# A change to a kernel

A Trainium2 kernel in Tile for eight cores. Each change is traced through the code before it is run; then its result is given, and at the end why.

## The inputs

From the reference program:

~~~python
D_MODEL = 1024
BATCH = 1
SEQ = 2048
DEPTH = 1
D_MIX = D_MODEL
DN_WIDTH = D_MIX // 2
DN_HEAD_K = 128
DN_HEAD_V = 128
DN_HEADS = DN_WIDTH // DN_HEAD_V
CONV_WIDTH = 4
CHUNK = 64
DF_WIDTH = D_MIX - DN_WIDTH
DF_HEAD_QK = 64
DF_HEAD_V = 2 * DF_HEAD_QK
DF_HEADS = DF_WIDTH // DF_HEAD_V
Q_BLOCK = 128
EPS = 1e-6
DN_QK = DN_HEADS * DN_HEAD_K
DN_V = DN_HEADS * DN_HEAD_V
DF_QK = DF_HEADS * 2 * DF_HEAD_QK
DF_V = DF_HEADS * DF_HEAD_V
COL_SIZES = (DN_QK, DN_QK, DN_V, DN_V, DN_HEADS, DN_HEADS, DF_QK, DF_QK, DF_V, DF_V)
IN_COLS = sum(COL_SIZES)
COL_OFFSETS = tuple(int(o) for o in np.cumsum(COL_SIZES)[:-1])
kernel_name = "hybrid_gdn_diffattn_parallel_heads"
_drawn_inputs = setup_float32
def setup_float32(seed: int = 0) -> dict:
    key = jax.random.key(0)
    ks = jax.random.split(key, 16)
    f32 = jnp.float32
    x = jax.random.normal(ks[0], (BATCH, SEQ, D_MODEL), f32)
    norm_gain = 1.0 + 0.05 * jax.random.normal(ks[1], (DEPTH, D_MODEL), f32)
    w_in = jax.random.normal(ks[2], (DEPTH, D_MODEL, IN_COLS), f32) * D_MODEL ** -0.5
    conv_w = jax.random.normal(ks[3], (DEPTH, CONV_WIDTH, DN_QK * 2 + DN_V), f32) * CONV_WIDTH ** -0.5
    a_log = jnp.log(jax.random.uniform(ks[4], (DEPTH, DN_HEADS), f32, 1.0, 16.0))
    dt = jnp.exp(jax.random.uniform(ks[5], (DEPTH, DN_HEADS), f32,
                                    math.log(1e-3), math.log(1e-1)))
    dt_bias = dt + jnp.log(-jnp.expm1(-dt))
    dn_out_gain = 1.0 + 0.05 * jax.random.normal(ks[6], (DEPTH, DN_HEAD_V), f32)
    q_gain = 1.0 + 0.05 * jax.random.normal(ks[7], (DEPTH, DF_HEAD_QK), f32)
    k_gain = 1.0 + 0.05 * jax.random.normal(ks[8], (DEPTH, DF_HEAD_QK), f32)
    lambda_q1 = 0.1 * jax.random.normal(ks[9], (DEPTH, DF_HEAD_QK), f32)
    lambda_k1 = 0.1 * jax.random.normal(ks[10], (DEPTH, DF_HEAD_QK), f32)
    lambda_q2 = 0.1 * jax.random.normal(ks[11], (DEPTH, DF_HEAD_QK), f32)
    lambda_k2 = 0.1 * jax.random.normal(ks[12], (DEPTH, DF_HEAD_QK), f32)
    df_out_gain = 1.0 + 0.05 * jax.random.normal(ks[13], (DEPTH, DF_HEAD_V), f32)
    w_out = jax.random.normal(ks[14], (DEPTH, D_MIX, D_MODEL), f32) * D_MIX ** -0.5
    return {"x": x, "norm_gain": norm_gain, "w_in": w_in, "conv_w": conv_w,
            "a_log": a_log, "dt_bias": dt_bias, "dn_out_gain": dn_out_gain,
            "q_gain": q_gain, "k_gain": k_gain, "lambda_q1": lambda_q1,
            "lambda_k1": lambda_k1, "lambda_q2": lambda_q2, "lambda_k2": lambda_k2,
            "df_out_gain": df_out_gain, "w_out": w_out}
def setup_float32(seed=0):
    import zlib
    import numpy as np
    out = dict(_drawn_inputs(seed))
    spreads = {}
    factors = {'dn_out_gain': 2.958,
     'q_gain': 3.467,
     'k_gain': 3.811,
     'lambda_q1': 27.087,
     'lambda_k1': 40.67,
     'lambda_k2': 27.496,
     'df_out_gain': 3.69,
     'lambda_q2': 8.0}
    for name, (base, spread) in spreads.items():
        noise = np.random.default_rng([zlib.crc32(name.encode()), seed]).standard_normal(out[name].shape)
        drawn = base * np.exp(spread * noise) if base else spread * noise
        out[name] = __import__('jax').numpy.asarray(drawn.astype(out[name].dtype))
    for name, factor in factors.items():
        out[name] = (out[name] * factor).astype(out[name].dtype)
    return out
def setup_inputs():
    return {k: jnp.asarray(v).astype(jnp.bfloat16) for k, v in setup_float32(0).items()}
~~~

## The kernel

This version passes the check below.

~~~python
import numpy as np
import ml_dtypes
from concourse import mybir, bass
from concourse.libnrt import PhysicalAddress, get_dma_mask_from_physical, logical_to_physical_core_id
BF = mybir.dt.bfloat16
F32 = mybir.dt.float32
ACTF = mybir.ActivationFunctionType
ALU = mybir.AluOpType
AX = mybir.AxisListType
NEG = -30000.0
EPS = 1e-6
NB = 8
def input_shard_spec():
    return {}
def _engines(ps, pd, taken, n):
    free = get_dma_mask_from_physical(ps, pd) & ~taken
    mine = [e for e in range(16) if free >> e & 1][:n]
    assert len(mine) == n
    return sum(1 << e for e in mine)
def p2p(tc, outs, fn, inc):
    with tc.collective(replica_groups=[list(range(8))], shared_outs=outs, sems=2) as tcc:
        passed = tcc.remote_sem_update_broadcast(tcc.sems[1]).ins
        for arm in tc.SwitchCoreId([mybir.EngineType.Pool], n=512):
            lg = arm.logical
            base, rank = lg - lg % 8, lg % 8
            taken = 0
            tr = []
            for dr, dst, src, n in sorted(fn(rank), key=lambda t: t[0] // 4 == rank // 4):
                pa = PhysicalAddress.from_phys(
                    logical_to_physical_core_id(base + dr, arm.node_id_4 & 1, trn_type="TRN2"))
                m = _engines(arm.pa.phys, pa.phys, taken, n)
                taken |= m
                tr.append(bass.RemoteDMATransfer(
                    dma_engine_mask=m, srcs=[src],
                    dsts=[bass.Dst(dst, rid=pa.rid, pnc=pa.pnc, write_sem=tcc.sems[0].sem)],
                    alu_op=bass.HOSTGEN_ALU_COPY))
            if tr:
                tcc.remote_dma_fused(tr)
            if inc(rank):
                tcc.wait_inc(tcc.sems[0], inc(rank), acquire=outs)
        tcc.wait_inc(tcc.sems[1], passed.remote_sem_inc(), acquire=outs)
def gather(tc, outs, pieces):
    with tc.collective(replica_groups=[list(range(8))], shared_outs=outs, sems=len(pieces) + 1) as tcc:
        passed = tcc.remote_sem_update_broadcast(tcc.sems[-1]).ins
        for arm in tc.SwitchCoreId([mybir.EngineType.Pool], n=512):
            lg = arm.logical
            rank = lg % 8
            pa = PhysicalAddress.from_phys(
                logical_to_physical_core_id(lg - rank, arm.node_id_4 & 1, trn_type="TRN2"))
            m = _engines(arm.pa.phys, pa.phys, 0, 8)
            for sem, f in zip(tcc.sems, pieces):
                dst, src = f(rank)
                tcc.remote_dma_fused([bass.RemoteDMATransfer(
                    dma_engine_mask=m, srcs=[src], dsts=[bass.Dst(dst, rid=pa.rid, pnc=pa.pnc, write_sem=sem.sem)],
                    alu_op=bass.HOSTGEN_ALU_COPY)])
            if rank == 0:
                for sem, o in zip(tcc.sems, outs):
                    tcc.wait_inc(sem, 64, acquire=[o])
        tcc.wait_inc(tcc.sems[-1], passed.remote_sem_inc(), acquire=outs)
def kernel(tc, ins, outs):
    nc = tc.nc
    out = outs[0]
    V, S, G, T, SY = nc.vector, nc.scalar, nc.gpsimd, nc.tensor, nc.sync
    pid = nc.sync.partition_id()
    s_r = pid % 2
    h_r = pid // 2
    i = np.arange(128)
    ident = np.eye(128)
    linc = (i[:, None] <= i[None, :]).astype(np.float32)
    mneg = np.where(i[:, None] > i[None, :], NEG, 0.0)
    mnegT = mneg.T
    ones = np.ones((128, 128))
    lv = [((i[:, None] < i[None, :]) & (i[:, None] >> (l + 1) == i[None, :] >> (l + 1))
           & (i[:, None] >> l != i[None, :] >> l)).astype(np.float32) for l in range(7)]
    cb = np.concatenate([ident, linc, mneg, mnegT, ones] + lv, axis=1).astype(ml_dtypes.bfloat16)
    NCB = cb.shape[1]
    cb_d = nc.inline_tensor(cb, name="cb_tab")
    sel = np.array([[[r % 2, 1 - r % 2, NEG * (1 - r % 2), 0.0]] for r in range(8)], dtype=np.float32)
    sel_d = nc.inline_tensor(sel, name="sel_tab")
    with tc.sbuf_pool(name="per", bufs=1) as per, tc.sbuf_pool(name="wk", bufs=3) as wk, \
            tc.psum_pool(name="pp", bufs=1) as pp:
        def pA(shape, dt=F32, tag="A"):
            return pp.tile(shape, dt, tag=tag, name=tag, bufs=1 if tag[:3] == "acc" else 2)
        def bc(ap, n):
            return ap.unsqueeze(2).to_broadcast([ap.shape[0], ap.shape[1], n])
        def bcm(ap, n):
            return ap.unsqueeze(1).to_broadcast([ap.shape[0], n, ap.shape[1]])
        x = ins["x"]
        wv = ins["w_in"][0].rearrange("(k p) c -> p k c", p=128)
        xT = per.tile([128, 8, NB, 144], BF, name="xT", tag="b1")
        wt = per.tile([128, 8, 642], BF, name="wt", tag="b7")
        wc = per.tile([128, 8, 384], BF, name="wc", tag="b3")
        xvt = x[0].rearrange("(j two t) d -> two j t d", two=2, t=128)
        def ld_x(j):
            SY.dma_start_transpose(out=xT[:, :, j, 16:144], in_=xvt[bass.ds(s_r, 1), j].squeeze(0))
        def ld_w(dst, off):
            SY.dma_start(out=dst, in_=wv[:, :, bass.ds(h_r * 128 + off, 128)])
        cbt = per.tile([128, NCB], BF, name="cbt")
        S.dma_start(out=cbt[:], in_=cb_d[:, :])
        IDN, LINC, MNEG, MNEGT, ONES = [cbt[:, 128 * k:128 * k + 128] for k in range(5)]
        LV = [cbt[:, 128 * (5 + k):128 * (6 + k)] for k in range(7)]
        gain = per.tile([128, 8], BF, name="gain")
        S.dma_start(out=gain[:], in_=ins["norm_gain"][0].rearrange("(k p) -> p k", p=128), allow_slow_non_contiguous=True)
        for j in range(3):
            ld_x(j)
        xh = per.tile([24, 1024], BF, name="xh", tag="c5")
        xv2 = x[0, 128:1920].rearrange("(j two t) d -> two j t d", two=2, t=128)
        SY.dma_start(out=xh[0:3, :], in_=x[0, 125:128, :])
        SY.dma_start(out=xh[3:24, :], in_=xv2[bass.ds(s_r, 1), :, 125:128, :].squeeze(0))
        selt = per.tile([128, 4], F32, name="selt")
        SY.dma_start(out=selt[:], in_=sel_d[bass.ds(pid, 1), 0, :].to_broadcast([128, 4]))
        ld_w(wc[:, :, 0:128], 0)
        ld_w(wc[:, :, 128:256], 512)
        ld_w(wc[:, :, 256:384], 1024)
        for j in range(3, 8):
            ld_x(j)
        ld_w(wt[:, :, 512:640], 1536)
        for k in range(4):
            ld_w(wt[:, :, 128 * k:128 * k + 128], 2056 + 512 * k)
        ba8 = per.tile([128, 8, 8], BF, name="ba8")
        S.dma_start(out=ba8[:], in_=wv[:, :, 2048:2056])
        cwt = per.tile([128, 3, 4], BF, name="cwt")
        h_a = nc.scalar.partition_id() // 2
        cwv = ins["conv_w"][0].rearrange("w (g c) -> c g w", g=3)
        for g in range(3):
            S.dma_start(out=cwt[:, g, :], in_=cwv[bass.ds(h_a * 128, 128), g, :], allow_slow_non_contiguous=True)
        small = per.tile([128, 2], BF, name="small")
        S.dma_start(out=small[:, 0:1], in_=ins["a_log"][0:1, bass.ds(h_a, 1)].to_broadcast([128, 1]))
        S.dma_start(out=small[:, 1:2], in_=ins["dt_bias"][0:1, bass.ds(h_a, 1)].to_broadcast([128, 1]))
        lamt = per.tile([128, 4, 64], BF, name="lamt")
        for k, nm in enumerate(["lambda_q1", "lambda_k1", "lambda_q2", "lambda_k2"]):
            G.dma_start(out=lamt[:, k, :], in_=ins[nm][0:1, :].to_broadcast([128, 64]))
        ogain = per.tile([128, 2], BF, name="ogain")
        G.dma_start(out=ogain[:, 0:1], in_=ins["dn_out_gain"][0].unsqueeze(1), allow_slow_non_contiguous=True)
        G.dma_start(out=ogain[:, 1:2], in_=ins["df_out_gain"][0].unsqueeze(1), allow_slow_non_contiguous=True)
        qkg = per.tile([64, 2], BF, name="qkg")
        G.dma_start(out=qkg[:, 0:1], in_=ins["q_gain"][0].unsqueeze(1), allow_slow_non_contiguous=True)
        G.dma_start(out=qkg[:, 1:2], in_=ins["k_gain"][0].unsqueeze(1), allow_slow_non_contiguous=True)
        ga = [per.tile([128, 2, 8, 256], F32, name=f"ga{i}") for i in range(2)]
        for i in range(2):
            G.memset(ga[i][:], 0.0)
        ga = [[t[:, n].bitcast(BF) for n in range(2)] for t in ga]
        hreg = nc.vector.partition_id() // 2
        wo = per.tile([128, 8, 1024], BF, name="wo")
        SY.dma_start(out=wo[:], in_=ins["w_out"][0].rearrange("(k p) c -> p k c", p=128))
        xr = per.tile([128, 2, 1024], BF, name="xr")
        xv3 = x[0].rearrange("(i b t) d -> b t i d", i=2, t=128)
        SY.dma_start(out=xr[:], in_=xv3[bass.ds(pid, 1)].squeeze(0))
        I32 = mybir.dt.int32
        def rsq(dst, src, n, scale, eps):
            p = src.shape[0]
            sh = [p] + (list(n) if isinstance(n, tuple) else [n])
            t = wk.tile(sh, F32, name="rsa", tag=f"rsa{n}")
            y = wk.tile(sh, I32, name="rsb", tag=f"rsb{n}")
            u = wk.tile(sh, F32, name="rsc", tag=f"rsc{n}")
            V.tensor_scalar(t[:], src, 0.5 * scale, 0.5 * eps if isinstance(eps, float) else eps, ALU.mult, ALU.add)
            V.tensor_scalar(y[:], t[:].bitcast(I32), 1, None, ALU.logical_shift_right)
            V.tensor_scalar(y[:], y[:], -1.0, float(0x5f3759df - 0x400000), ALU.mult, ALU.add)
            yf = y[:].bitcast(F32)
            for it in range(2):
                V.tensor_tensor(u[:], yf, yf, ALU.mult)
                V.tensor_tensor(u[:], u[:], t[:], ALU.mult)
                V.scalar_tensor_tensor(dst if it else yf, u[:], 1.5, yf, ALU.subtract, ALU.mult)
        def fold(t):
            V.tensor_tensor(t, t, bc(gain[:], t.shape[2]), ALU.mult)
        fold(wc[:, :, 0:128])
        fold(wc[:, :, 128:256])
        fold(wc[:, :, 256:384])
        V.tensor_copy(wt[:, :, 640:641], ba8[:, :, bass.ds(hreg, 1)])
        V.tensor_copy(wt[:, :, 641:642], ba8[:, :, bass.ds(hreg + 4, 1)])
        fold(wt[:, :, 512:642])
        dg = per.tile([128, 3, 4, 128], BF, name="dg")
        for g in range(3):
            for w in range(4):
                V.tensor_scalar(dg[:, g, w, :], IDN, cwt[:, g, w:w + 1], None, ALU.mult)
        hs = per.tile([24, 1], F32, name="hs")
        hr = per.tile([24, 1], F32, name="hr")
        V.tensor_scalar(xh[0:3, :], xh[0:3, :], selt[0:3, 0:1], None, ALU.mult)
        pt = pA([128, 8, 24], BF, tag="D")
        for k in range(8):
            T.transpose(pt[:, k, :], xh[:, 128 * k:128 * k + 128], IDN[0:24, 0:24])
        V.tensor_copy(xT[:, :, :, 13:16], pt[:].rearrange("p k (j t) -> p k j t", t=3))
        hj = wk.tile([24, 1024], BF, name="xsq", tag="xsq", bufs=2)
        S.activation(hj[:], xh[:], ACTF.Square, accum_out=hs[:])
        rsq(hr[:], hs[:], 1, 1.0 / 1024, EPS)
        rxb = per.tile([128, NB, 131], F32, name="rxb", tag="c0")
        def spread(dst, r, n):
            d2 = wk.tile([n, 2, n], BF, name="d2", tag=f"d2{n}", bufs=2)
            V.tensor_scalar(d2[:, 0, :], IDN[0:n, 0:n], r, None, ALU.mult)
            V.scalar_tensor_tensor(d2[:, 1, :], IDN[0:n, 0:n], r, d2[:, 0, :], ALU.mult, ALU.subtract)
            p = pA([128, n], tag="S")
            T.matmul(p[:], ONES[0:n, :], d2[:, 0, :], start=True, stop=False)
            T.matmul(p[:], ONES[0:n, :], d2[:, 1, :], start=False, stop=True)
            S.copy(dst, p[:] if n == 128 else p[:].rearrange("p (j t) -> p j t", t=3))
        spread(rxb[:, :, 0:3], hr[:], 24)
        rx = per.tile([128, NB], F32, name="rx")
        ssx = per.tile([128, NB], F32, name="ssx")
        exx2 = per.tile([128, NB], F32, name="exx2")
        for (j0, j1) in ((0, 3), (3, 6), (6, 8)):
            p = pA([128, 4], tag="S")
            for j in range(j0, j1):
                xsq = wk.tile([128, 8, 128], BF, name="xsq", tag="xsq", bufs=2)
                S.activation(xsq[:], xT[:, :, j, 16:144], ACTF.Square)
                for k in range(8):
                    T.matmul(p[:, j - j0:j - j0 + 1], xsq[:, k, :], ONES[:, 0:1], start=k == 0, stop=k == 7)
            V.tensor_copy(ssx[:, j0:j1], p[:, 0:j1 - j0])
            rsq(rx[:, j0:j1], ssx[:, j0:j1], j1 - j0, 1.0 / 1024, EPS)
            for j in range(j0, j1):
                spread(rxb[:, j, 3:131], rx[:, j:j + 1], 128)
        V.tensor_scalar(exx2[:], ssx[:], EPS / 1024, EPS * EPS, ALU.mult, ALU.add)
        pC = per.tile([128, 3, NB, 131], BF, name="pC", tag="b2")
        npc = 0
        for (j0, j1) in ((0, 3), (3, 6), (6, 8)):
            for g in range(3):
                p = pA([128, (j1 - j0), 131], tag=("D", "D", "A", "acc0", "acc1", "A")[npc % 6])
                npc += 1
                for k in range(8):
                    T.matmul(p[:], wc[:, k, 128 * g:128 * g + 128], xT[:, k, j0:j1, 13:144], start=k == 0, stop=k == 7)
                V.tensor_tensor(pC[:, g, j0:j1, :], p[:], rxb[:, j0:j1, :], ALU.mult)
        zs_dn = per.tile([128, NB, 128], BF, name="zs_dn")
        zs_df = per.tile([128, NB, 128], BF, name="zs_df")
        hrx = per.tile([128, NB], F32, name="hrx")
        ba = per.tile([128, 2, NB], F32, name="ba")
        def silu2(dst, p_ap, j):
            th = wk.tile([128, 128], F32, name="th")
            S.activation(th[:], p_ap, ACTF.Tanh, scale=hrx[:, j:j + 1])
            V.scalar_tensor_tensor(dst, th[:], 1.0, p_ap, ALU.add, ALU.mult)
        V.tensor_scalar(hrx[:], rx[:], 0.5, None, ALU.mult)
        for j in range(NB):
            p2 = pA([128, 130])
            for k in range(8):
                T.matmul(p2[:], xT[:, k, j, 16:144], wt[:, k, 512:642], start=k == 0, stop=k == 7)
            V.tensor_scalar(ba[:, :, j], p2[:, 128:130], rx[:, j:j + 1], None, ALU.mult)
            silu2(zs_dn[:, j, :], p2[:, 0:128], j)
        gates = per.tile([128, 2], F32, name="gates")
        S.activation(gates[:, 0:1], small[:, 0:1], ACTF.Exp)
        V.tensor_copy(gates[:, 1:2], small[:, 1:2])
        beta = per.tile([128, NB], F32, name="beta")
        S.activation(beta[:], ba[:, 0, :], ACTF.Tanh, scale=0.5)
        hbeta = per.tile([128, NB], F32, name="hbeta")
        V.tensor_scalar(beta[:], beta[:], 0.5, 0.5, ALU.mult, ALU.add)
        V.tensor_scalar(hbeta[:], beta[:], 0.5, None, ALU.mult)
        av = per.tile([128, NB], F32, name="av")
        V.tensor_scalar(av[:], ba[:, 1, :], gates[:, 1:2], None, ALU.add)
        aab = per.tile([128, NB], F32, name="aab")
        V.scalar_tensor_tensor(aab[:], av[:], -1.0, av[:], ALU.mult, ALU.max)
        ex = per.tile([128, NB], F32, name="ex")
        S.activation(ex[:], aab[:], ACTF.Exp, scale=-1.0)
        lnv = per.tile([128, NB], F32, name="lnv")
        S.activation(lnv[:], ex[:], ACTF.Ln, bias=1.0)
        sp = per.tile([128, NB], F32, name="sp")
        V.scalar_tensor_tensor(sp[:], av[:], 0.0, lnv[:], ALU.max, ALU.add)
        gg = per.tile([128, NB], F32, name="gg")
        V.tensor_scalar(gg[:], sp[:], gates[:, 0:1], -1.0, ALU.mult, ALU.mult)
        g_hi = per.tile([128, NB], BF, name="g_hi")
        g_lo = per.tile([128, NB], BF, name="g_lo")
        V.tensor_copy(g_hi[:], gg[:])
        V.tensor_tensor(g_lo[:], gg[:], g_hi[:], ALU.subtract)
        pg = pA([128, 2, NB], tag="D")
        T.matmul(pg[:, 0, :], LINC, g_hi[:], start=True, stop=False)
        T.matmul(pg[:, 0, :], LINC, g_lo[:], start=False, stop=True)
        T.matmul(pg[:, 1, :], ONES, g_hi[:], start=True, stop=False)
        T.matmul(pg[:, 1, :], ONES, g_lo[:], start=False, stop=True)
        gc = per.tile([128, 2, NB], F32, name="gc")
        V.tensor_copy(gc[:], pg[:])
        ngc = per.tile([128, NB], F32, name="ngc")
        V.tensor_scalar(ngc[:], gc[:, 0, :], -1.0, None, ALU.mult)
        gd = per.tile([128, 3, NB], F32, name="gd")
        V.tensor_copy(gd[:, 0, :], gc[:, 0, :])
        V.tensor_tensor(gd[:, 1, :], gc[:, 1, :], gc[:, 0, :], ALU.subtract)
        V.tensor_copy(gd[:, 2, :], gc[:, 1, :])
        eg = per.tile([128, 3, NB], F32, name="eg")
        S.activation(eg[:], gd[:], ACTF.Exp)
        YB = per.tile([128, NB, 4, 128], BF, name="YB")
        kh = per.tile([128, NB, 128], BF, name="kh", tag="c1")
        kdec = per.tile([128, NB, 128], BF, name="kdec")
        qg = per.tile([128, NB, 128], BF, name="qg")
        rqk = per.tile([128, 2, NB], F32, name="rqk")
        qkT = per.tile([128, NB, 2, 128], BF, name="qkT", tag="b5")
        decT = per.tile([128, NB, 128], BF, name="decT", tag="c2")
        ssy = per.tile([128, 2, NB], F32, name="ssy")
        for j2 in range(NB // 2):
            for j in (2 * j2, 2 * j2 + 1):
                p = pA([128, 3, 128], tag="D")
                for g in range(3):
                    for w in range(4):
                        T.matmul(p[:, g, :], pC[:, g, j, w:w + 128], dg[:, g, w, :], start=w == 0, stop=w == 3)
                th = wk.tile([128, 3, 128], F32, name="th3")
                S.activation(th[:], p[:], ACTF.Tanh, scale=0.5)
                V.scalar_tensor_tensor(YB[:, j, 0:3, :], th[:], 1.0, p[:], ALU.add, ALU.mult)
                jq = wk.tile([128, 128], BF, name="jq")
                for c in range(2):
                    S.activation(jq[:], YB[:, j, c, :], ACTF.Square, accum_out=ssy[:, c, j:j + 1])
                G.tensor_scalar(qg[:, j, :], YB[:, j, 0, :], eg[:, 0, j:j + 1], None, ALU.mult)
                pd = pA([128, 128], tag="acc0")
                T.matmul(pd[:], g_hi[:, j:j + 1].to_broadcast([128, 128]), LINC, start=True, stop=False)
                T.matmul(pd[:], g_lo[:, j:j + 1].to_broadcast([128, 128]), LINC, start=False, stop=False)
                T.matmul(pd[:], IDN, MNEG, start=False, stop=True)
                S.activation(decT[:, j, :], pd[:], ACTF.Exp, bias=ngc[:, j:j + 1])
            js2 = slice(2 * j2, 2 * j2 + 2)
            rsq(rqk[:, :, js2], ssy[:, :, js2], (2, 2), 1.0, 4 * EPS)
            pt = pA([128, 2, 2, 128], BF, tag="acc1")
            for j in (2 * j2, 2 * j2 + 1):
                V.tensor_scalar(kh[:, j, :], YB[:, j, 1, :], rqk[:, 1, j:j + 1], None, ALU.mult)
                V.tensor_scalar(YB[:, j, 3, :], kh[:, j, :], eg[:, 0, j:j + 1], -2.0, ALU.mult, ALU.mult)
                G.tensor_scalar(kdec[:, j, :], kh[:, j, :], eg[:, 1, j:j + 1], None, ALU.mult)
                T.transpose(pt[:, j % 2, 1, :], YB[:, j, 0, :], IDN)
                T.transpose(pt[:, j % 2, 0, :], kh[:, j, :], IDN)
            S.copy(qkT[:, js2], pt[:])
        for k in range(4):
            fold(wt[:, :, 128 * k:128 * k + 128])
        qkgs = per.tile([64, 2], F32, name="qkgs")
        V.tensor_scalar(qkgs[:, 0:1], qkg[:, 0:1], 0.125, None, ALU.mult)
        V.tensor_copy(qkgs[:, 1:2], qkg[:, 1:2])
        KTo = per.tile([128, 2, NB, 128], BF, name="KTo")
        VV = per.tile([128, NB, 130], BF, name="VV")
        VVo = per.tile([128, NB, 130], BF, name="VVo")
        QT = per.tile([128, 2, NB, 128], BF, name="QT")
        KTw = per.tile([128, 2, NB, 128], BF, name="KTw")
        for t in (KTw, KTo, QT):
            G.memset(t[64:128].bitcast(F32), 0.0)
        G.memset(KTw[64:66], 1.0)
        G.memset(KTo[64:66], 1.0)
        G.memset(VV[:, :, 128:130], 1.0)
        for j in range(NB):
            p = pA([128, 512])
            for k in range(8):
                T.matmul(p[:], xT[:, k, j, 16:144], wt[:, k, 0:512], start=k == 0, stop=k == 7)
            if j % 2 == 0:
                qk = wk.tile([128, 2, 4, 64], F32, name="qk", bufs=2)
                ss = wk.tile([128, 2, 4], F32, name="ss")
            S.copy(qk[:, j % 2], p[:, 0:256])
            S.activation(VV[:, j, 0:128], p[:, 256:384], ACTF.Copy, scale=rx[:, j:j + 1])
            silu2(zs_df[:, j, :], p[:, 384:512], j)
            sq = wk.tile([128, 4, 64], F32, name="sq")
            G.tensor_tensor(sq[:], qk[:, j % 2], qk[:, j % 2], ALU.mult)
            V.tensor_reduce(ss[:, j % 2], sq[:], AX.X, ALU.add)
            V.tensor_scalar(ss[:, j % 2], ss[:, j % 2], 1.0 / 64, exx2[:, j:j + 1], ALU.mult, ALU.add)
            if j % 2:
                rr = wk.tile([128, 2, 4], F32, name="rr")
                rsq(rr[:], ss[:], (2, 4), 1.0, 0.0)
                qkn = wk.tile([128, 2, 4, 64], BF, name="qkn", bufs=2)
                V.tensor_tensor(qkn[:].rearrange("p a c d -> p (a c) d"), qk[:].rearrange("p a c d -> p (a c) d"),
                                bc(rr[:].rearrange("p a c -> p (a c)"), 64), ALU.mult)
                pt = pA([64, 2, 4, 128], BF, tag="S")
                for a in range(2):
                    for c in range(4):
                        T.transpose(pt[:, a, c, :], qkn[:, a, c, :], IDN)
                for a in range(2):
                    S.activation(QT[0:64, :, j - 1 + a, :], pt[:, a, 0:2, :], ACTF.Copy, scale=qkgs[:, 0:1])
                    V.tensor_scalar(KTw[0:64, :, j - 1 + a, :], pt[:, a, 2:4, :], qkgs[:, 1:2], None, ALU.mult)
        p2p(tc, [KTo[:], VVo[:]],
            lambda r: [(r ^ 1, KTo[0:64], KTw[0:64], 8), (r ^ 1, VVo[:], VV[:], 8)], lambda r: 16)
        hp = tc.high_priority(offset=600)
        hp.__enter__()
        AT = per.tile([128, NB, 128], BF, name="AT", tag="c3")
        QKT = per.tile([128, NB, 128], BF, name="QKT")
        for j in range(NB):
            p = pA([128, 2, 128], tag="D")
            T.matmul(p[:], qkT[:, j, 0, :], qkT[:, j], start=True, stop=True)
            V.scalar_tensor_tensor(AT[:, j, :], p[:, 0, :], beta[:, j:j + 1], decT[:, j, :], ALU.mult, ALU.mult)
            V.tensor_tensor(QKT[:, j, :], p[:, 1, :], decT[:, j, :], ALU.mult)
        X = per.tile([128, NB, 128], BF, name="X", tag="c4")
        XT = per.tile([128, NB, 128], BF, name="XT")
        for b in range(2):
            js = slice(4 * b, 4 * b + 4)
            bt = wk.tile([128, 4, 128], BF, name="bt")
            V.tensor_tensor(bt[:], AT[:, js], bcm(LV[0], 4), ALU.mult)
            V.tensor_tensor(XT[:, js], bcm(IDN, 4), bt[:], ALU.subtract)
            pt = pA([128, 4, 128], BF, tag="D")
            for i4 in range(4):
                T.transpose(pt[:, i4, :], XT[:, 4 * b + i4, :], IDN)
            S.copy(X[:, js], pt[:])
        for l in range(1, 7):
            for b in range(2):
                js = slice(4 * b, 4 * b + 4)
                bt = wk.tile([128, 4, 128], BF, name="bt")
                V.tensor_tensor(bt[:], AT[:, js], bcm(LV[l], 4), ALU.mult)
                py = pA([128, 4, 128], tag="D")
                for i4 in range(4):
                    T.matmul(py[:, i4, :], bt[:, i4, :], X[:, 4 * b + i4, :], start=True, stop=True)
                yy = wk.tile([128, 4, 128], BF, name="yy")
                S.activation(yy[:], py[:], ACTF.Copy, scale=-1.0)
                if l < 6:
                    px = pA([128, 4, 128], tag="acc0")
                    T.matmul(px[:], IDN, X[:, js], start=True, stop=False, skip_group_check=True)
                    for i4 in range(4):
                        T.matmul(px[:, i4, :], XT[:, 4 * b + i4, :], yy[:, i4, :], start=False, stop=True,
                                 skip_group_check=True)
                pxt = pA([128, 4, 128], tag="acc1")
                for i4 in range(4):
                    T.matmul(pxt[:, i4, :], yy[:, i4, :], XT[:, 4 * b + i4, :], start=True, stop=True)
                if l < 6:
                    S.copy(X[:, js], px[:])
                V.tensor_tensor(XT[:, js], XT[:, js], pxt[:], ALU.add)
        UW = per.tile([128, NB, 256], BF, name="UW", tag="b3")
        MNw = per.tile([128, NB, 256], BF, name="MNw", tag="c0")
        MN = per.tile([128, 2, NB, 256], BF, name="MN", tag="b2")
        PT = per.tile([128, NB, 128], BF, name="PT")
        for j in range(NB):
            p = pA([128, 256], tag="D")
            T.matmul(p[:], XT[:, j, :], YB[:, j, 2:4, :], start=True, stop=True)
            V.tensor_scalar(UW[:, j, :], p[:], hbeta[:, j:j + 1], None, ALU.mult)
            p = pA([128, 256], tag="acc0")
            T.matmul(p[:, 0:128], UW[:, j, 128:256], kdec[:, j, :], start=True, stop=True)
            T.matmul(p[:, 128:256], kdec[:, j, :], UW[:, j, 0:128], start=True, stop=True)
            S.copy(MNw[:, j, :], p[:])
        egl = per.tile([128, 2, NB], F32, name="egl")
        eglw = per.tile([128, NB], F32, name="eglw")
        V.tensor_copy(eglw[:], eg[:, 2, :])
        def mn_send(r):
            s = r % 2
            return [(r, MN[:, s], MNw[:], 4), (r ^ 1, MN[:, s], MNw[:], 4),
                    (r, egl[:, s], eglw[:], 4), (r ^ 1, egl[:, s], eglw[:], 4)]
        p2p(tc, [MN[:], egl[:]], mn_send, lambda r: 16)
        for j in range(NB):
            p = pA([128, 128], tag="acc1")
            T.matmul(p[:], qg[:, j, :], IDN, start=True, stop=False)
            T.matmul(p[:], UW[:, j, 128:256], QKT[:, j, :], start=False, stop=True)
            V.tensor_copy(PT[:, j, :], p[:])
        s_pe = nc.tensor.partition_id() % 2
        Sf = per.tile([128, 128], F32, name="Sf")
        V.memset(Sf[:], 0.0)
        Sp = [per.tile([128, 2, 128], BF, name=f"Sp{j}") for j in range(NB)]
        V.memset(Sp[0][:, 0, :], 0.0)
        def scan_step(n):
            j, sl = n // 2, n % 2
            p = pA([128, 128], tag="D")
            T.matmul(p[:], IDN, MN[:, sl, j, 128:256], start=True, stop=False)
            T.matmul(p[:], MN[:, sl, j, 0:128], Sp[j][:, sl, :], start=False, stop=True)
            V.scalar_tensor_tensor(Sp[(n + 1) // 2][:, (n + 1) % 2, :], Sf[:], egl[:, sl, j:j + 1], p[:], ALU.mult, ALU.add)
            if n < 14:
                V.scalar_tensor_tensor(Sf[:], Sf[:], egl[:, sl, j:j + 1], p[:], ALU.mult, ALU.add)
        mT = [per.tile([128, 4, 2, 128], BF, name=f"mT{i}", tag=("c2", "c3")[i]) for i in range(2)]
        ogs = per.tile([128, 2], F32, name="ogs")
        V.tensor_scalar(ogs[:, 0:1], ogain[:, 0:1], 0.5, None, ALU.mult)
        V.tensor_scalar(ogs[:, 1:2], ogain[:, 1:2], 0.4, None, ALU.mult)
        def gate(o_ap, r_ap, zs, kind, j):
            m = wk.tile([128, 128], BF, name="mx", bufs=8)
            V.scalar_tensor_tensor(m[:], o_ap, r_ap, zs[:, j, :], ALU.mult, ALU.mult)
            return m
        def flip(ms, kind, i):
            pt = pA([128, 4, 128], BF, tag="D")
            for jj, m in enumerate(ms):
                T.transpose(pt[:, jj, :], m[:], IDN)
            S.activation(mT[i][:, :, kind, :], pt[:], ACTF.Copy, scale=ogs[:, kind:kind + 1])
        rqs = per.tile([128, 3, NB], F32, name="rqs")
        V.tensor_scalar(rqs[:, 0, :], rqk[:, 0, :], 128.0 ** -0.5, None, ALU.mult)
        V.scalar_tensor_tensor(rqs[:, 1, :], rqs[:, 0, :], 1.0 / 128, rqs[:, 0, :], ALU.mult, ALU.mult)
        V.tensor_tensor(rqs[:, 2, :], rqs[:, 0, :], rx[:], ALU.mult)
        def dn_out(g):
            p = pA([128, 4, 128], tag="A")
            so = wk.tile([128, 4], F32, name="so")
            for i4 in range(4):
                j = 4 * g + i4
                T.matmul(p[:, i4, :], PT[:, j, :], Sp[j][:, bass.ds(s_pe, 1), :].squeeze(1), start=True, stop=False)
                T.matmul(p[:, i4, :], QKT[:, j, :], UW[:, j, 0:128], start=False, stop=True)
                jk = wk.tile([128, 128], BF, name="jk")
                S.activation(jk[:], p[:, i4, :], ACTF.Square, accum_out=so[:, i4:i4 + 1])
            r = wk.tile([128, 4], F32, name="r1")
            V.tensor_tensor(r[:], so[:], rqs[:, 1, 4 * g:4 * g + 4], ALU.mult)
            rsq(r[:], r[:], 4, 1.0, EPS)
            V.tensor_tensor(r[:], r[:], rqs[:, 2, 4 * g:4 * g + 4], ALU.mult)
            return [gate(p[:, i4, :], r[:, i4:i4 + 1], zs_dn, 0, 4 * g + i4) for i4 in range(4)]
        hp.__exit__(None, None, None)
        lp = per.tile([128, 2, 64], F32, name="lp")
        V.tensor_tensor(lp[:, 0, :], lamt[:, 0, :], lamt[:, 1, :], ALU.mult)
        V.tensor_tensor(lp[:, 1, :], lamt[:, 2, :], lamt[:, 3, :], ALU.mult)
        lsum = per.tile([128, 2], F32, name="lsum")
        V.tensor_reduce(lsum[:], lp[:], AX.X, ALU.add)
        lexp = per.tile([128, 2], F32, name="lexp")
        S.activation(lexp[:], lsum[:], ACTF.Exp)
        lamc = per.tile([128, 6], F32, name="lamc")
        V.scalar_tensor_tensor(lamc[:, 0:1], lexp[:, 1:2], -0.2, lexp[:, 0:1], ALU.add, ALU.subtract)
        V.scalar_tensor_tensor(lamc[:, 1:2], lamc[:, 0:1], -1.0, lamc[:, 0:1], ALU.mult, ALU.max)
        V.tensor_scalar(lamc[:, 1:2], lamc[:, 1:2], 1.0, None, ALU.max)
        V.reciprocal(lamc[:, 2:3], lamc[:, 1:2])
        V.tensor_tensor(lamc[:, 3:4], lamc[:, 0:1], lamc[:, 2:3], ALU.mult)
        V.scalar_tensor_tensor(lamc[:, 4:5], lamc[:, 2:3], 0.5 * EPS, lamc[:, 2:3], ALU.mult, ALU.mult)
        V.tensor_scalar(lamc[:, 4:5], lamc[:, 4:5], 1e-37, None, ALU.max)
        V.tensor_scalar(lamc[:, 5:6], lamc[:, 2:3], 1.8446743e19, None, ALU.mult)
        V.tensor_tensor(lamc[:, 5:6], lamc[:, 5:6], lamc[:, 5:6], ALU.mult)
        maskO = per.tile([128, 128], BF, name="maskO")
        V.tensor_scalar(maskO[:], ONES, selt[:, 2:3], None, ALU.mult)
        mpad = per.tile([128, 2, 4, 66], BF, name="mpad")
        G.memset(mpad[:], 0.0)
        mA = [per.tile([128, 4, 2, 128], BF, name=f"mA{i}", tag=("c1", "mA1")[i]) for i in range(2)]
        yo = [per.tile([128, 2, 512], BF, name=f"yo{i}", tag=("c4", "c5")[i]) for i in range(2)]
        def rowmax(g):
            mx = wk.tile([128, 2, 4, 4], F32, name="mx4", bufs=2)
            np_ = 2 * (g + 1)
            for jj in range(4):
                j = 4 * g + jj
                for c in range(2):
                    srcs = ((KTw, 0), (KTo, 1))
                    pieces = [(t, o, a, min(a + 4, j + 1)) for (t, o) in srcs for a in range(0, j + 1, 4)]
                    for n, (t, o, a, b) in enumerate(pieces):
                        p = pA([128, 512])
                        w = 128 * (b - a)
                        last = b == j + 1
                        if last:
                            T.matmul(p[:, w - 128:w], IDN, MNEGT if o == 0 else maskO[:], start=True, stop=False,
                                     skip_group_check=True)
                        T.matmul(p[:, 0:w], QT[:, c, j, :], t[:, c, a:b, :], start=not last, stop=True,
                                 skip_group_check=True)
                        V.tensor_reduce(mx[:, c, jj, n:n + 1], p[:, 0:w], AX.X, ALU.max)
            nm = wk.tile([128, 2, 4], F32, name="nm")
            V.tensor_reduce(nm[:], mx[:, :, :, 0:np_], AX.X, ALU.max, negate=True)
            V.tensor_copy(mpad[:, :, :, 64], nm[:])
            V.tensor_tensor(mpad[:, :, :, 65], nm[:], mpad[:, :, :, 64], ALU.subtract)
            pt = pA([66, 2, 4, 128], BF)
            for c in range(2):
                for jj in range(4):
                    T.transpose(pt[:, c, jj, :], mpad[:, c, jj, :], IDN)
            V.tensor_copy(QT[64:66, 0, 4 * g:4 * g + 4, :], pt[64:66, 0])
            S.copy(QT[64:66, 1, 4 * g:4 * g + 4, :], pt[64:66, 1])
        gated = [None, None]
        def attend(g):
            o1 = wk.tile([128, 4, 128], F32, name="o1", bufs=2)
            for c in range(2):
                acc = [pA([128, 2, 130], tag=f"acc{i}") for i in range(2)]
                def scores(o, jk):
                    kt = (KTw, KTo)[o]
                    j0 = max(jk, 4 * g)
                    w = 128 * (4 * g + 4 - j0)
                    p = pA([128, 512], tag="S")
                    if jk >= 4 * g:
                        T.matmul(p[:, 0:128], IDN, MNEG if o == 0 else maskO[:], start=True, stop=False,
                                 skip_group_check=True)
                    T.matmul(p[:, 0:w], kt[:, c, jk, :], QT[:, c, j0:4 * g + 4, :], start=jk < 4 * g, stop=True,
                             skip_group_check=True)
                    e = wk.tile([128, 512], BF, name="pexp")
                    S.activation(e[:, 0:w], p[:, 0:w], ACTF.Exp)
                    return e, o, jk, j0
                def values(n, e, o, jk, j0):
                    for j in range(j0, 4 * g + 4):
                        jj = j - 4 * g
                        T.matmul(acc[jj // 2][:, jj % 2, 0:129], e[:, 128 * (j - j0):128 * (j - j0) + 128],
                                 (VV, VVo)[o][:, jk, 0:129], start=n == 0 and jj % 2 == 0, stop=o == 1 and jk == j,
                                 skip_group_check=True)
                prev = None
                for n, (o, jk) in enumerate((o, jk) for jk in range(4 * g + 4) for o in range(2)):
                    cur = scores(o, jk)
                    if prev:
                        values(n - 1, *prev)
                    prev = cur
                    yield
                values(8 * g + 7, *prev)
                if c == 0:
                    rl = wk.tile([128, 4], F32, name="rl", bufs=4)
                    for i in range(2):
                        V.reciprocal(rl[:, 2 * i:2 * i + 2], acc[i][:, :, 128])
                    V.tensor_scalar(rl[:], rl[:], lamc[:, 2:3], None, ALU.mult)
                    for jj in range(4):
                        V.tensor_scalar(o1[:, jj, :], acc[jj // 2][:, jj % 2, 0:128], rl[:, jj:jj + 1], None, ALU.mult)
                yield
            rl = wk.tile([128, 4], F32, name="rl", bufs=4)
            for i in range(2):
                V.reciprocal(rl[:, 2 * i:2 * i + 2], acc[i][:, :, 128])
            V.tensor_scalar(rl[:], rl[:], lamc[:, 3:4], None, ALU.mult)
            so = wk.tile([128, 4], F32, name="so")
            for jj in range(4):
                V.scalar_tensor_tensor(o1[:, jj, :], acc[jj // 2][:, jj % 2, 0:128], rl[:, jj:jj + 1], o1[:, jj, :],
                                       ALU.mult, ALU.add)
                jk = wk.tile([128, 128], BF, name="jk")
                S.activation(jk[:], o1[:, jj, :], ACTF.Square, accum_out=so[:, jj:jj + 1])
            r = wk.tile([128, 4], F32, name="r1")
            rsq(r[:], so[:], 4, 1.0 / 128, lamc[:, 4:5])
            V.scalar_tensor_tensor(r[:], so[:], lamc[:, 5:6], r[:], ALU.is_le, ALU.mult)
            V.tensor_tensor(r[:], r[:], rx[:, 4 * g:4 * g + 4], ALU.mult)
            gated[g] = [gate(o1[:, jj, :], r[:, jj:jj + 1], zs_df, 1, 4 * g + jj) for jj in range(4)]
        ov = out[0].rearrange("(i b t) d -> i b t d", i=2, t=128)
        def exchange(i):
            p2p(tc, [mA[i][:]],
                lambda r: [(2 * hh + r % 2, mA[i][:, r // 2], mT[i][:, hh], 4) for hh in range(4)], lambda r: 16)
        def project(i):
            for n in range(2):
                p = pA([128, 512], tag="D")
                for k in range(8):
                    T.matmul(p[:], mA[i][:, k % 4, k // 4, :], wo[:, k, 512 * n:512 * n + 512],
                             start=k == 0, stop=k == 7)
                V.tensor_tensor(yo[i][:, n, :], xr[:, i, 512 * n:512 * n + 512], p[:], ALU.add)
        def collect(i):
            gather(tc, [ga[i][0], ga[i][1]], [lambda r, n=n: (ga[i][n][:, r], yo[i][:, n, :]) for n in range(2)])
            for n in range(2):
                for b in range(2):
                    SY.dma_start(out=ov[i, 4 * b:4 * b + 4, :, 512 * n:512 * n + 512].rearrange("b t d -> t b d"),
                                 in_=ga[i][n][:, 4 * b:4 * b + 4])
        rowmax(0)
        rowmax(1)
        with tc.manual_schedule(engines={mybir.EngineType.PE}):
            a0, a1 = attend(0), attend(1)
            def run(g, k):
                for _ in range(k):
                    next(g, None)
            n = 0
            run(a0, 10)
            for _ in range(8):
                scan_step(n)
                run(a0, 1)
                n += 1
            run(a0, 99)
            d0 = dn_out(0)
            while n < 11:
                scan_step(n)
                run(a1, 1)
                n += 1
            flip(d0, 0, 0)
            flip(gated[0], 1, 0)
            exchange(0)
            while n < 15:
                scan_step(n)
                run(a1, 1)
                n += 1
            run(a1, 2)
            d1 = dn_out(1)
            run(a1, 4)
            flip(d1, 0, 1)
            run(a1, 2)
            project(0)
            collect(0)
            run(a1, 99)
            flip(gated[1], 1, 1)
            exchange(1)
            project(1)
            collect(1)
~~~

## The check

Each version is built for the chip and then run in the instruction-level simulator with its race detector on. The run must end, and the outputs must be finite and agree with the reference within bounds. A version can fail by a data race, a semaphore race, a deadlock, NaN or inf, wrong values, a read of memory that it has not written, or a refusal by the build. The simulator fills memory that was never written with NaN and refuses most reads of bytes that still belong to an earlier tile. Tile gives a tile its slot at its first write; tiles of one tag take their slots in the order in which the code first writes them, while other ready work may be reordered; a deadlock over slots is found when the kernel is built. The race detector takes semaphore waits and drains, with what follows from them, as order. Queue order serves between TensorE's matmuls and transposes, except in the row-tile case below; on another engine it does not order a compute instruction's write after an earlier compute instruction's read, whatever the distance. It also counts as data races, when nothing orders them, two engines on one PSUM bank and 32-partition quadrant, reads included; two matmuls from different row tiles of one tiling mode into one bank and quadrant; and two Pool instructions in which different Q7 cores both read or both write the same 16 partitions, the cores being counted from each operand's start partition. A wait on an engine's compute instruction covers its earlier compute instructions. Most reads of SBUF or PSUM bytes last written under another tensor's name are refused, padding included.

## Change 1, to the kernel above

~~~diff
--- before.py
+++ after.py
@@ -161,14 +161,16 @@
                 V.tensor_tensor(u[:], yf, yf, ALU.mult)
                 V.tensor_tensor(u[:], u[:], t[:], ALU.mult)
                 V.scalar_tensor_tensor(dst if it else yf, u[:], 1.5, yf, ALU.subtract, ALU.mult)
-        def fold(t):
-            V.tensor_tensor(t, t, bc(gain[:], t.shape[2]), ALU.mult)
-        fold(wc[:, :, 0:128])
-        fold(wc[:, :, 128:256])
-        fold(wc[:, :, 256:384])
+        gainf = per.tile([128, 8], F32, name="gainf")
+        V.tensor_copy(gainf[:], gain[:])
+        def fold(e, t, c0, c1):
+            for k in range(8):
+                e.tensor_scalar(t[:, k, c0:c1], t[:, k, c0:c1], gainf[:, k:k + 1], None, ALU.mult)
+        fold(V, wc, 0, 128)
+        fold(V, wc, 128, 384)
         V.tensor_copy(wt[:, :, 640:641], ba8[:, :, bass.ds(hreg, 1)])
         V.tensor_copy(wt[:, :, 641:642], ba8[:, :, bass.ds(hreg + 4, 1)])
-        fold(wt[:, :, 512:642])
+        fold(V, wt, 512, 642)
         dg = per.tile([128, 3, 4, 128], BF, name="dg")
         for g in range(3):
             for w in range(4):
@@ -180,33 +182,44 @@
         for k in range(8):
             T.transpose(pt[:, k, :], xh[:, 128 * k:128 * k + 128], IDN[0:24, 0:24])
         V.tensor_copy(xT[:, :, :, 13:16], pt[:].rearrange("p k (j t) -> p k j t", t=3))
-        hj = wk.tile([24, 1024], BF, name="xsq", tag="xsq", bufs=2)
+        hj = wk.tile([24, 1024], BF, name="xsq", tag="xsq", bufs=3)
         S.activation(hj[:], xh[:], ACTF.Square, accum_out=hs[:])
         rsq(hr[:], hs[:], 1, 1.0 / 1024, EPS)
         rxb = per.tile([128, NB, 131], F32, name="rxb", tag="c0")
-        def spread(dst, r, n):
+        def hilo(r, n):
+            q = wk.tile([r.shape[0], 2, n], F32, name="hl", tag=f"hl{n}")
+            b16 = wk.tile([r.shape[0], n], BF, name="hb", tag=f"hb{n}")
+            V.tensor_copy(b16[:], r)
+            V.tensor_copy(q[:, 0, :], b16[:])
+            V.tensor_tensor(q[:, 1, :], r, q[:, 0, :], ALU.subtract)
+            return q
+        def spread(dst, q, j, n):
             d2 = wk.tile([n, 2, n], BF, name="d2", tag=f"d2{n}", bufs=2)
-            V.tensor_scalar(d2[:, 0, :], IDN[0:n, 0:n], r, None, ALU.mult)
-            V.scalar_tensor_tensor(d2[:, 1, :], IDN[0:n, 0:n], r, d2[:, 0, :], ALU.mult, ALU.subtract)
+            V.tensor_scalar(d2[:, 0, :], IDN[0:n, 0:n], q[:, 0, j:j + 1], None, ALU.mult)
+            V.tensor_scalar(d2[:, 1, :], IDN[0:n, 0:n], q[:, 1, j:j + 1], None, ALU.mult)
             p = pA([128, n], tag="S")
             T.matmul(p[:], ONES[0:n, :], d2[:, 0, :], start=True, stop=False)
             T.matmul(p[:], ONES[0:n, :], d2[:, 1, :], start=False, stop=True)
             S.copy(dst, p[:] if n == 128 else p[:].rearrange("p (j t) -> p j t", t=3))
-        spread(rxb[:, :, 0:3], hr[:], 24)
         rx = per.tile([128, NB], F32, name="rx")
         ssx = per.tile([128, NB], F32, name="ssx")
         exx2 = per.tile([128, NB], F32, name="exx2")
-        for (j0, j1) in ((0, 3), (3, 6), (6, 8)):
+        groups = ((0, 3), (3, 6), (6, 8))
+        psx = []
+        for (j0, j1) in groups:
             p = pA([128, 4], tag="S")
             for j in range(j0, j1):
-                xsq = wk.tile([128, 8, 128], BF, name="xsq", tag="xsq", bufs=2)
+                xsq = wk.tile([128, 8, 128], BF, name="xsq", tag="xsq", bufs=3)
                 S.activation(xsq[:], xT[:, :, j, 16:144], ACTF.Square)
                 for k in range(8):
                     T.matmul(p[:, j - j0:j - j0 + 1], xsq[:, k, :], ONES[:, 0:1], start=k == 0, stop=k == 7)
             V.tensor_copy(ssx[:, j0:j1], p[:, 0:j1 - j0])
             rsq(rx[:, j0:j1], ssx[:, j0:j1], j1 - j0, 1.0 / 1024, EPS)
+        spread(rxb[:, :, 0:3], hilo(hr[:], 1), 0, 24)
+        for (j0, j1) in groups:
+            q = hilo(rx[:, j0:j1], j1 - j0)
             for j in range(j0, j1):
-                spread(rxb[:, j, 3:131], rx[:, j:j + 1], 128)
+                spread(rxb[:, j, 3:131], q, j - j0, 128)
         V.tensor_scalar(exx2[:], ssx[:], EPS / 1024, EPS * EPS, ALU.mult, ALU.add)
         pC = per.tile([128, 3, NB, 131], BF, name="pC", tag="b2")
         npc = 0
@@ -307,8 +320,8 @@
                 T.transpose(pt[:, j % 2, 1, :], YB[:, j, 0, :], IDN)
                 T.transpose(pt[:, j % 2, 0, :], kh[:, j, :], IDN)
             S.copy(qkT[:, js2], pt[:])
-        for k in range(4):
-            fold(wt[:, :, 128 * k:128 * k + 128])
+        fold(G, wt, 0, 256)
+        fold(G, wt, 256, 512)
         qkgs = per.tile([64, 2], F32, name="qkgs")
         V.tensor_scalar(qkgs[:, 0:1], qkg[:, 0:1], 0.125, None, ALU.mult)
         V.tensor_copy(qkgs[:, 1:2], qkg[:, 1:2])
~~~

### Trace

1. The diff, in order.
   - `gainf` is new in `per`: [128, 8] F32, 32 B. It is written by one `V.tensor_copy`.
   - `fold` becomes eight `tensor_scalar` calls over k, in place on `wc` and `wt`, with `gainf[:, k:k + 1]` as pointer scalar.
   - Tag `xsq` goes from 2 to 3 buffers.
   - `hilo` adds tags `hl{n}` and `hb{n}` for n = 1, 3, 2, at the pool default of 3 buffers.
   - `spread` takes a hi/lo pair, and its calls move after all three `rsq` groups. `psx` is an unused Python list.
   - The last folds of `wt` move to Pool, as 256-column halves.

2. Does the new fold cover the same bytes?
   - `fold(V, wc, 0, 128)` and `fold(V, wc, 128, 384)` cover 384 columns for each k.
   - `fold(V, wt, 512, 642)` follows the two copies into columns 640 and 641.
   - The Pool folds cover 0:256 and 256:512.
   - At k = 0 the factor is `gain[:, 0]`, at k = 4 `gain[:, 4]`, at k = 7 `gain[:, 7]`. The old broadcast `bc(gain[:], t.shape[2])` used the same factors.
   - The fp32 copy of a bf16 gain is exact, so the products are unchanged.

3. Can Pool legally run these folds?
   - Operands and scalar are in SBUF and begin at partition 0. `G.tensor_scalar(qg[:, j, :], ..., eg[:, 0, j:j + 1], ...)` already uses an F32 pointer scalar there.
   - Each core reads and writes its own 16 partitions of `wt`, so no core reads another's fold output.
   - The reader is the TensorE loop with `wt[:, k, 0:512]`. It comes after the folds in the code and touches the same tile, so Tile supplies the wait.
   - The earlier `p2` loop reads 512:642, which these folds do not write.
   - The SY loads of 0:512 precede the folds on that tile and are waited on.

4. Does `hilo` reproduce the old split?
   - `b16` is bf16(r), `q[:, 0]` is that value in fp32, and `q[:, 1]` is r minus it.
   - `d2[:, 0]` holds hi on the diagonal and `d2[:, 1]` the bf16 of lo. Previously the second was `IDN*r - d2[:, 0]`, the same number.
   - Shapes: for `hr`, `r.shape[0]` is 24, `q` is [24, 2, 1], and `IDN[0:24, 0:24]` takes `q[:, 0, 0:1]`.
   - For the groups, `q` is [128, 2, 3] twice and [128, 2, 2] once, with index j - j0 in 0..2 or 0..1. All are in range.

5. Is everything written before it is read?
   - `hr` is written by `rsq(hr[:], hs[:], ...)` before `hilo(hr[:], 1)`.
   - All of `rx` is written in the first loop, before the second loop calls `hilo`.
   - `rxb[:, :, 0:3]` and `rxb[:, j, 3:131]` for j = 0..7 are complete before the `pC` loop reads `rxb`.

6. Can slots deadlock?
   - PSUM tag `S` has two buffers: three sum tiles come first, then nine spread tiles. Each sum tile is released by the copy into `ssx`, each spread tile by its `S.copy`.
   - `xsq` sees `hj` and then eight squares through three slots. Each square is freed by its eight matmuls.
   - `hl3` is used twice with three buffers. No tile waits for a later one of its own tag.

7. PSUM arithmetic: within a sum tile each column runs its k = 0..7 chain to the end before the next column's `start`. The cleared bits therefore belong to no open group. Each spread pair is likewise alone in its bank.

8. Space is the remaining place. Tiles pad to 32 B per partition, and same-tag tiles share slots of the largest size. `per`, before the change:
   - b1 18432, b7 10272, b3 6144, `cbt` 3072, `gain` 32, c5 2048: 40000.
   - `selt` 32, `ba8` 128, `cwt` 32, `small` 32, `lamt` 512, `ogain` 32, `qkg` 32: 40800.
   - two `ga` 32768, `wo` 16384, `xr` 4096, `dg` 3072, `hs` and `hr` 64: 97184.
   - c0 4192, `rx`/`ssx`/`exx2` 96, b2 8192, two `zs` 4096: 113760.
   - gate vectors from `hrx` to `eg` 736, `YB` 8192, c1 2048, `kdec` 2048, `qg` 2048, `rqk` 64: 128896.
   - b5 4096, c2 2048, `ssy` 64, `qkgs` 32, `KTo`/`QT`/`KTw` 12288, `VV`/`VVo` 4160: 151584.
   - c3, `QKT`, c4, `XT`, `PT` 10240, `egl`/`eglw` 96, `Sf` 512, eight `Sp` 4096: 166528.
   - `ogs` 32, `rqs` 96, `lp` 512, three lambda tiles 96, `maskO` 256, `mpad` 1056, mA1 2048: 170624.

9. `wk`, before the change:
   - `rsa`/`rsb`/`rsc` for six n values: 18 tags × 3 × 32 = 1728. `xsq` 4096, `d224` 192, `d2128` 1024: 7040.
   - `th` 1536, `th3` 4608, `jq` 768, `qk` 4096, `ss` 96, `sq` 3072, `rr` 96, `qkn` 2048: 23360.
   - `bt` 3072, `yy` 3072, `mx` 2048, `so` 96, `jk` 768, `r1` 96, `mx4` 256, `nm` 96: 32864.
   - `o1` 4096, `rl` 128, `pexp` 3072: 40160.

   The sum is 170624 + 40160 = 210784 B.

10. What is the limit? The Trainium skill's SBUF page gives 224 KiB active per partition less 16 KiB of descriptor scratch, about 208 KiB, or 212992 B. The old kernel leaves 2208 B.

11. Growth: `gainf` 32, the third `xsq` slot 2048, and six `hl`/`hb` tags × 3 × 32 = 576, together 2656 B. The new total is 213440 B, 448 B over. Does anything shrink? No `per` tile is removed, and `d2` keeps its two buffers. Both pools are opened in one `with` and stay open to the end, so neither gives space to the other. Nothing printed closes this.

12. Weighing. Dataflow, ordering and numerics close: the riskiest new access is the Pool fold of `wt`, closed by Tile's wait before `wt[:, k, 0:512]` is read. What stays open is space, at 448 B past a limit stated as approximate. Had the slack been slightly larger, the version would pass. On the count, the build is expected to find no room for the pools, before anything runs.

Verdict before the run: the build refuses it (chance of passing: 38 in 100).

### Result

The version was refused by the build.

~~~text
ValueError: Not enough space for pool "wk" with 41.78125 kb per partition, max_allocated=0 in MemoryType.SB. There was 41.1875 kb per partition left
Pool allocated at kernel.py:97
~~~

## Trying a fix

Step 11 found this fault: `wk` asks for 41.78125 kb, exactly its 42784 B, and 41.1875 kb (42176 B) are left, 608 B short. The repair must free that much; `dg`, dead after the convolution, can lend its slot to the later `PT` and keep the third `xsq` buffer.

~~~diff
--- before.py
+++ after.py
@@ -172,5 +172,5 @@
         V.tensor_copy(wt[:, :, 641:642], ba8[:, :, bass.ds(hreg + 4, 1)])
         fold(V, wt, 512, 642)
-        dg = per.tile([128, 3, 4, 128], BF, name="dg")
+        dg = per.tile([128, 3, 4, 128], BF, name="dg", tag="c6")
         for g in range(3):
             for w in range(4):
@@ -410,5 +410,5 @@
         MNw = per.tile([128, NB, 256], BF, name="MNw", tag="c0")
         MN = per.tile([128, 2, NB, 256], BF, name="MN", tag="b2")
-        PT = per.tile([128, NB, 128], BF, name="PT")
+        PT = per.tile([128, NB, 128], BF, name="PT", tag="c6")
         for j in range(NB):
             p = pA([128, 256], tag="D")
~~~

Sharing `c6` removes the 2048 B of `PT` from `per`, leaving 44224 B for a 42784 B `wk`, so 1440 B spare. `PT` now waits for the last convolution read of `dg`; no such matmul depends on `PT`, so no deadlock is expected. Each `PT[:, j, :]` is wholly written before it is read. What remains is a fault in the moved folds or spreads that the refusal hid, which the trace makes unlikely. Chance of passing: 89 in 100.

The patched version passed the check.

The run confirms that the pools now fit and that the refusal hid no second fault that the check finds; the patched version was not run on a chip. The 1440 B spare is a count, which no message shows. The patch cures the fault for the check, since the demand on `per` really falls, and every part of the change stays. It gives up any overlap of `PT` writes with the last reads of `dg`. `XT` could probably take that slot instead (not run).

## Why change 1 failed

The rule is the builder's, shown by the message: a pool must fit in what the earlier pools leave per partition.

Before the change `wk` came to 40160 B, and without the 32 B of `gainf` in `per`, 42208 B would have been left for it. By this count the old kernel had 2048 B spare, and that slack protected the same pools. The change adds 2656 B in all.

On a chip. The build refuses this version, so no program exists and nothing reaches a chip.

The trace in hindsight. The forecast was right. Steps 8 to 11 decided it, and the growth of `wk` that step 11 counts holds to the byte.

Step 11, "448 B over", and step 12, which repeats the 448 B: the shortfall is 608 B.

Step 10, "The old kernel leaves 2208 B": by the message's figures it left 2048 B. The trace's `per` total recounts to 170656 B with `gainf`; adding the space left gives 212832 B, 160 B below the 212992 B used. No printed line shows where those 160 B go. The Trainium skill's SBUF page gives the limit as about 208 KiB.

The doubt in step 12 over an approximate limit is settled for this kernel by the message.

To carry over. When a change raises `bufs` or adds pool tags in a kernel that nearly fills SBUF, add up both pools in bytes, each small tag padded and multiplied by its buffers. Treat the roughly 208 KiB limit as an upper figure: here 160 B less was available.
